# A change to a kernel

A Trainium2 kernel in raw Bass. Each change is traced through the code before it is run; then its result is given, and at the end why.

## The inputs

From the reference program:

~~~python
D_MODEL = 1024
BATCH = 1
SEQ = 1024
DEPTH = 1
N_MIXERS = 3
PLE_DIM = 256
EPS = 1e-6
ATTN_HEADS = 16
ATTN_KV_HEADS = 4
ATTN_HEAD_DIM = 64
WINDOW = 128
ATTN_BLOCK = 128
CONV_WIDTH = 31
SSM_EXPAND = 2
SSM_D_INNER = SSM_EXPAND * D_MODEL
SSM_HEAD_DIM = 64
SSM_HEADS = SSM_D_INNER // SSM_HEAD_DIM
SSM_GROUPS = 8
SSM_STATE = 128
SSM_CONV = 4
SSM_CHUNK = 128
MLP_HIDDEN = 4 * D_MODEL
kernel_name = "hybrid_swa_conformer_ssd_trunk"
~~~

The reference program's inputs, by name, type and shape:

~~~text
x: float32 [1, 1024, 1024]
p: float32 [1, 1, 1024, 256]
mix_norm_g: float32 [1, 1024]
mlp_norm_g: float32 [1, 1024]
ple_norm_g: float32 [1, 1024]
a_wqkv: float32 [1, 1024, 1536]
a_q_norm_g: float32 [1, 64]
a_k_norm_g: float32 [1, 64]
a_sinks: float32 [1, 16]
a_wo: float32 [1, 1024, 1024]
b_w_pw1: float32 [0, 1024, 2048]
b_b_pw1: float32 [0, 2048]
b_w_dw: float32 [0, 31, 1024]
b_b_dw: float32 [0, 1024]
b_ln_g: float32 [0, 1024]
b_ln_b: float32 [0, 1024]
b_w_pw2: float32 [0, 1024, 1024]
b_b_pw2: float32 [0, 1024]
c_w_in: float32 [0, 1024, 6176]
c_w_conv: float32 [0, 4, 4096]
c_b_conv: float32 [0, 4096]
c_dt_bias: float32 [0, 32]
c_A_log: float32 [0, 32]
c_D: float32 [0, 32]
c_norm_g: float32 [0, 2048]
c_w_out: float32 [0, 2048, 1024]
m_w1: float32 [1, 1024, 4096]
m_w2: float32 [1, 4096, 1024]
ple_w_proj: float32 [1, 256, 1024]
ple_w_gate: float32 [1, 1024, 1024]
~~~

## The kernel

This version passes the check below. Parts that the changes do not touch are left out, as marked.

~~~python
from contextlib import ExitStack
import concourse.bass as bass
from concourse import mybir
F32 = mybir.dt.float32
F32R = mybir.dt.float32r
ALU = mybir.AluOpType
ACT = mybir.ActivationFunctionType
AX = mybir.AxisListType
P = 128
BANK = 512
EPS = 1e-6
HI, LO = 0, 1
# ... lines 13 to 19 stand in the diff
    H = sinks.shape[0]
    QKV = wqkv.shape[1]
    KV = (QKV // HD - H) // 2
    G = H // KV
    NB = T // P
    KT = D // P
    NG = w1.shape[1] // BANK
    MT = BANK // P
    PT = p.shape[1] // P
    NC = D // BANK
    GROUPS = KV
    assert (KT, NB, G, KV, HD, NG, PT, NC) == (8, 8, 4, 4, 64, 8, 2, 2)
# ... lines 32 to 43 left out
    with ExitStack() as ctx:
        def sem(name):
            return ctx.enter_context(nc.semaphore(name))
        def sb(name, shape, dt, where=ctx):
            return where.enter_context(nc.sbuf_tensor(name, shape, dt))
# ... lines 49 to 56 left out
        ident = sb("ident", [P, P], F32)
        gq_col = sb("gq_col", [P, 1], F32)
        gq_s = sb("gq_s", [P, 1], F32)
        gk_col = sb("gk_col", [P, 1], F32)
        sink = sb("sink", [P, H], F32)
        nsink = sb("nsink", [P, H], F32)
        half = sb("half", [P, 8], F32)
        warm = sb("warm", [P, 1], F32)
# ... lines 65 to 79 stand in the diff
        xT = sb("xT", [P, 2, KT, P], F32R, in_a)
        kn = sb("kn", [P, 2 * KV * HD], F32, in_a)
        qn = sb("qn", [P, H * HD], F32, in_a)
        qT = sb("qT", [P, H, P], F32R, in_a)
# ... lines 84 to 90 stand in the diff
        xn = sb("xn", [P, D], F32, in_a)
        xb = sb("xb", [P, D], F32, in_a)
        in_a.close()
        in_b = ExitStack()
        uT = sb("uT", [P, 2, KT, T], F32R, in_b)
# ... lines 96 to 109 stand in the diff
        w1_s = WB[:].rearrange("p (s k n) -> p s k n", s=2, k=KT)
        w2_s = WA[:, 0:8192].rearrange("p (s k n) -> p s k n", s=2, k=MT)
        hid = WA[:, 8192:16384].rearrange("p (s k n) -> p s k n", s=2, k=MT)
        g1_s = WA[:, 0:8192].rearrange("p (s k n) -> p s k n", s=2, k=KT)
# ... lines 114 to 124 stand in the diff
        raw_in = [sem(f"raw_in{i}") for i in range(8)]
        ring_in = [sem(f"ring_in{i}") for i in range(2)]
# ... lines 127 to 142 left out
        x_squared = sem("x_squared")
        x_var = sem("x_var")
        x_rstd = sem("x_rstd")
# ... lines 146 to 148 left out
        xT_ready = sem("xT_ready")
        projected = {X: sem(f"{X}_projected") for X in PARTS}
        squared = {X: sem(f"{X}_squared") for X in PARTS}
        summed = {X: sem(f"{X}_summed") for X in PARTS}
        var_ready = {X: sem(f"{X}_var_ready") for X in PARTS}
        rstd_ready = {X: sem(f"{X}_rstd_ready") for X in PARTS}
        normed = {X: sem(f"{X}_normed") for X in PARTS}
        turned = {X: sem(f"{X}_turned") for X in PARTS}
        T_hi = {X: sem(f"{X}_T_hi") for X in PARTS}
        T_ready = {X: sem(f"{X}_T_ready") for X in PARTS}
        k_shifted = sem("k_shifted")
        v_staged = sem("v_staged")
        v_shifted = sem("v_shifted")
        v_hi = sem("v_hi")
        v_ready = sem("v_ready")
# ... lines 164 to 172 stand in the diff
        pT_hi = sem("pT_hi")
        pT_ready = sem("pT_ready")
# ... lines 175 to 205 left out
        def stand(eng, s, value):
            eng.wait_ge(s, value)
            if not isinstance(value, int):
                eng.sem_inc(passed, 1)
        def wait(eng, s, value):
            if not isinstance(value, int) or value > 0:
                eng.wait_ge(s, value)
        def split_to(kind, k, s):
            return {"kv": lambda: wq_kv[:, s, 2 * k:2 * k + 2, :],
                    "q0": lambda: wq_q[:, s, 2 * k:2 * k + 2, 0:BANK],
                    "q8": lambda: wq_q[:, s, 2 * k:2 * k + 2, BANK:D],
# ... lines 217 to 219 left out
                    "proj": lambda: wp_s[:, s, k, :]}[kind]()
        def shaped(raw, like):
# ... lines 222 to 227 stand in the diff
            return (ps[2], ps[3]) if odd else (ps[0], ps[1])
        @block.sync
        def _(sp):
            sp.dma_start(xb[:], x[0:P, :]).then_inc(x_in, 16)
            sp.dma_start(gain[:], mix_g.partition_broadcast(P)).then_inc(gain_in, 16)
# ... lines 233 to 239 stand in the diff
                sp.wait_ge(xn_ready, b)
# ... lines 241 to 247 stand in the diff
                sp.wait_ge(h_added, 2 * b)
                sp.dma_start(xr[:], x[bass.ds(b * P, P), :]).then_inc(xr_in, 16)
            for k in range(4):
                if k >= 2:
                    sp.wait_ge(w_split, U_W1 + k - 1)
                else:
                    sp.wait_ge(w_split, U_W1)
                sp.dma_start(ring[:, k % 2, :].rearrange("p (k n) -> p k n", k=2),
                             rows_of(w1, k, 0, BANK)).then_inc(ring_in[k % 2], 16)
                if k == 1:
                    sp.wait_ge(biased, H * NB)
                    sp.dma_start(xr[:], x[0:P, :]).then_inc(xr_in, 16)
# ... lines 260 to 292 left out
        def _(pool):
# ... lines 294 to 299 left out
            def row_norm(squares, var_sem, rstd_sem, b):
                stand(pool, squares, b + 1)
                pool.tensor_scalar(row_var[:], row_ssq[:], 1.0 / D, EPS, ALU.mult, ALU.add).then_inc(var_sem, 1)
                pool.wait_ge(var_sem, b + 1)
                pool.tensor_tensor(row_rstd[:], row_var[:], half[:, 0:1], ALU.pow).then_inc(rstd_sem, 1)
            def head_norm(X, b):
                stand(pool, summed[X], b + 1)
                pool.tensor_scalar(var[X][:], ssq[X][:], 1.0 / HD, EPS, ALU.mult, ALU.add).then_inc(var_ready[X], 1)
                pool.wait_ge(var_ready[X], b + 1)
                pool.tensor_tensor(rstd[X][:], var[X][:], half[:, 0:NH[X]], ALU.pow).then_inc(rstd_ready[X], 1)
# ... lines 310 to 321 left out
            def bias_of(h, cols, ready):
                slope = 2.0 ** (-8.0 * (h + 1) / H)
                pool.tensor_scalar(bias[:, h, cols], dist[:, cols], -slope, 1.0, ALU.mult, ALU.mult).then_inc(ready, 1)
            pool.memset(bias[:, :, 0:P], MASKED).then_inc(bias_first, 1)
# ... lines 326 to 333 stand in the diff
                stand(pool, scores_ready, 8 * b)
                copy(kT[:, :, :, 0, :].rearrange("p s v n -> p (s v) n"),
                     kT[:, :, :, 1, :].rearrange("p s v n -> p (s v) n")).then_inc(k_shifted, 1)
# ... lines 337 to 351 stand in the diff
                    shift_k(1)
# ... lines 353 to 363 stand in the diff
            body(NB - 1, last=True)
            for k in range(1, KT, 2):
                pool.wait_ge(wo_hi, k + 1)
                pool.tensor_tensor(wo_s[:, LO, k, :], wo_raw[:, k, :], wo_s[:, HI, k, :].bitcast(F32),
                                   ALU.subtract).then_inc(wo_odd, 1)
            with pool.Fori(0, 2 * NB) as b:
                row_norm(h_squared, h_var, h_rstd, b)
        @block.scalar
        def _(act):
            def hi_unit(u, kind, k, free=()):
                for s, v in free:
                    wait(act, s, v)
                if isinstance(u, int) and u < U_W1:
                    act.wait_ge(raw_in[u % 8], 16 * (u // 8 + 1))
                    raw = RES[:, u % 8, :]
                else:
                    act.wait_ge(ring_in[k % 2], (u - (U_W1 + k % 2)) * 8 + 16)
                    raw = ring[:, k % 2, :]
                dst = split_to(kind, k, HI)
                nc.scalar.activation(dst, shaped(raw, dst), ACT.Copy).then_inc(w_hi, 1)
            def wo_hi_unit(k):
                act.wait_ge(projected["q8"], NB)
                act.wait_ge(wo_in[k], 16)
                nc.scalar.activation(wo_s[:, HI, k, :], wo_raw[:, k, :], ACT.Copy).then_inc(wo_hi, 1)
            def x_squares(b):
                act.wait_ge(x_in, 16 * (b + 1))
                wait(act, xT_done, 2 * b)
                nc.scalar.activation(xn[:], xb[:], ACT.Square, accum_out=row_ssq[:]).then_inc(x_squared, 1)
            def xT_hi_half(b, hf):
                act.wait_ge(xT_done, 2 * b + (1 + hf))
                wait(act, projected["q8"], b)
                nc.scalar.activation(xT[:, HI, 4 * hf:4 * hf + 4, :], tr_bank[hf][:].rearrange("p (k n) -> p k n", k=4),
# ... lines 396 to 411 stand in the diff
                return vz[:, slot, s, HD:(2 * KV + 1) * HD].rearrange("p (v a d) -> p v a d", v=KV, a=2)[:, :, 0, :]
            def v_hi_part(b):
                act.wait_ge(v_staged, b + 1)
                if isinstance(b, int) and b == 0:
                    act.wait_ge(zeros_ready, 2)
                wait(act, v_shifted, b)
# ... lines 418 to 444 stand in the diff
                    wait(act, pv_done, t)
                    nc.scalar.activation(pT[:, HI, kt, :], pT_bank[kt][:], ACT.Copy).then_inc(pT_hi, 1)
            def attention_out(n, j):
# ... lines 448 to 451 left out
                nc.scalar.activation(dst, pv_bank[:, 0:2 * P], ACT.Copy).then_inc(attended, 1)
            def before(n, j, lag):
                return (n, j - lag) if j >= lag else (n - 1, j - lag + GROUPS)
            def body(n, first=False, last=False, x_too=True):
                for j in range(GROUPS):
                    t = 4 * n + j
                    if j == 0:
                        part_squares("q8", n)
# ... lines 460 to 478 stand in the diff
                        v_hi_part(n)
                    if not (first and j < 1):
                        pT_hi_part(t - 1)
                    if j == 1 and x_too:
# ... lines 483 to 492 left out
            def oT_hi_half(b, hf):
# ... lines 494 to 498 left out
                wait(act, wo_half, 2 * b + (hf - 1))
                src = RES[:].rearrange("p b n -> p (b n)")[:, bass.ds(b * D + hf * BANK, BANK)]
                nc.scalar.activation(oT[:, hf, HI, :], src, ACT.Copy).then_inc(oT_hi, 1)
            for col, g in ((gq_col, gq), (gk_col, gk)):
                for a in range(2):
                    act.dma_start(col[a * HD:(a + 1) * HD, :], g.rearrange("(d a) -> d a", a=1)).then_inc(consts_in, 16)
            act.dma_start(sink[:], sinks.partition_broadcast(P)).then_inc(consts_in, 16)
            act.wait_ge(half_ready, 1)
# ... lines 507 to 526 stand in the diff
            body(NB - 2, x_too=False)
            body(NB - 1, last=True, x_too=False)
# ... lines 529 to 531 left out
            def h_squares(b, summed_sem, base, bb):
                act.wait_ge(attended, NB * GROUPS)
                wait(act, uT_done, 2 * bb)
                stand(act, summed_sem, base + 2 * b + 2)
                src = RES[:].rearrange("p b n -> p (b n)")[:, bass.ds(b * D, D)]
                nc.scalar.activation(hn[:], src, ACT.Square, accum_out=row_ssq[:]).then_inc(h_squared, 1)
# ... lines 538 to 618 left out
        def _(dve):
            def lo_unit(u, kind, k):
                raw = RES[:, u % 8, :] if isinstance(u, int) and u < U_W1 else ring[:, k % 2, :]
                dst, top = split_to(kind, k, LO), split_to(kind, k, HI)
                dve.wait_ge(w_hi, u + 1)
                nc.vector.tensor_tensor(dst, shaped(raw, dst), top.bitcast(F32), ALU.subtract).then_inc(w_split, 1)
            def x_norm(b):
                dve.wait_ge(x_rstd, b + 1)
                nc.vector.scalar_tensor_tensor(out=xn[:], in0=xb[:], scalar=row_rstd[:], in1=gain[:],
                                               op0=ALU.mult, op1=ALU.mult).then_inc(xn_ready, 1)
            def xT_lo_half(b, hf):
                dve.wait_ge(xT_hi, 2 * b + (1 + hf))
                nc.vector.tensor_tensor(xT[:, LO, 4 * hf:4 * hf + 4, :], tr_bank[hf][:].rearrange("p (k n) -> p k n", k=4),
                                        xT[:, HI, 4 * hf:4 * hf + 4, :].bitcast(F32),
                                        ALU.subtract).then_inc(xT_ready, 1)
# ... lines 634 to 647 stand in the diff
                    proj_bank[X][:, 0:cols].rearrange("p (h d) -> p h d", d=HD).unsqueeze(2)
                    .to_broadcast([P, NH[X], 2, HD]),
# ... lines 650 to 668 stand in the diff
                dve.wait_ge(v_hi, b + 1)
                nc.vector.tensor_tensor(values(LO), vnext[:].rearrange("p (v d) -> p v d", v=KV),
                                        values(HI).bitcast(F32), ALU.subtract).then_inc(v_ready, 1)
            def add_bias(n, j, first):
                t, i = 4 * n + j, j % 2
                for r in range(G):
                    if r == 0:
                        if first:
                            dve.wait_ge(bias_first, 1 + H)
                        else:
                            dve.wait_ge(bias_full, G * (j + 1))
                        wait(dve, probs_turned, 2 * t - 2)
# ... lines 681 to 703 stand in the diff
                    dve.wait_ge(pT_hi, 2 * t + (1 + kt))
                    nc.vector.tensor_tensor(pT[:, LO, kt, :], pT_bank[kt][:], pT[:, HI, kt, :].bitcast(F32),
                                            ALU.subtract).then_inc(pT_ready, 1)
# ... lines 707 to 739 stand in the diff
                    if last and j == 1:
# ... lines 741 to 746 left out
            def wo_even_unit(k):
                dve.wait_ge(wo_hi, k + 1)
                nc.vector.tensor_tensor(wo_s[:, LO, k, :], wo_raw[:, k, :], wo_s[:, HI, k, :].bitcast(F32),
                                        ALU.subtract).then_inc(wo_even, 1)
            def oT_lo_half(b, hf):
                dve.wait_ge(oT_hi, 2 * b + (hf + 1))
                nc.vector.tensor_tensor(oT[:, hf, LO, :], flat[:, bass.ds(b * D + hf * BANK, BANK)],
                                        oT[:, hf, HI, :].bitcast(F32), ALU.subtract).then_inc(oT_ready, 1)
            dve.wait_ge(consts_in, 16 * 5)
            nc.vector.tensor_scalar(nsink[:], sink[:], -1.0, None, ALU.mult)
            nc.vector.tensor_scalar(gq_s[:], gq_col[:], HD ** -0.5, None, ALU.mult).then_inc(scales_ready, 1)
# ... lines 758 to 778 stand in the diff
            body(NB - 2, x_too=False)
            body(NB - 1, last=True, x_too=False)
            pT_lo_part(NB * GROUPS - 1)
            def add_attention(b, odd):
# ... lines 783 to 785 left out
                for c in range(NC):
                    nc.vector.tensor_tensor(flat[:, bass.ds(b * D + c * BANK, BANK)], ps[2 * odd + c][:],
                                            xr[:, c * BANK:(c + 1) * BANK], ALU.add).then_inc(h_added, 1)
# ... lines 789 to 825 left out
            def hid_lo_part(g, i):
                cols = slice((i // MT) * BANK, (i // MT + 1) * BANK)
# ... lines 828 to 830 left out
            def add_group(g, b, c):
                dve.wait_ge(w2_done, 16 * g + (2 * b + c + 1))
                wait(dve, h_summed, 16 * g + (2 * b + c - 15))
                cols = slice(c * BANK, (c + 1) * BANK)
# ... lines 835 to 860 left out
            def add_gated(s):
                c, b = s // NB, s % NB
                cols = slice(c * BANK, (c + 1) * BANK)
# ... lines 864 to 871 left out
            for q in range(4):
                cols = slice((q % 2) * BANK, (q % 2 + 1) * BANK)
                dve.wait_ge(eT_hi, q + 1)
                nc.vector.tensor_tensor(eT[:, LO, q // 2, cols], ps[q][:], eT[:, HI, q // 2, cols].bitcast(F32),
                                        ALU.subtract).then_inc(eT_ready, 1)
            for k in range(PT):
                lo_unit(U_PROJ + k, "proj", k)
            add_gated(0)
            add_gated(1)
            for s in range(2, NB * NC):
                if s < 6:
                    lo_unit(U_GATE1 + s - 2, "gate1", s - 2)
                add_gated(s)
        @block.tensor
        def _(pe):
# ... lines 887 to 892 stand in the diff
                        kt = 4 * hf + k
                        mm = nc.tensor.transpose(tr_bank[hf][:, k * P:(k + 1) * P], xn[:, kt * P:(kt + 1) * P], ident[:])
# ... lines 895 to 908 stand in the diff
                    for i, (s, m) in enumerate(PASSES):
                        mm = nc.tensor.matmul(proj_bank[X][:], xT[:, s, kt, :], w[:, m, kt, at:at + BANK],
                                              start=(kt == 0 and i == 0), stop=(kt == KT - 1 and i == 2))
# ... lines 912 to 944 stand in the diff
                    for m in (HI, LO):
                        mm = nc.tensor.matmul(dst, qT[:, G * j + r, :], kT[:, m, j, :, :].rearrange("p a n -> p (a n)"),
                                              start=(m == HI), stop=(m == LO))
                    if r % 2 == 1:
                        mm.then_inc(scores_ready, 1)
            def turn_probs(n, j):
                t = 4 * n + j
                pe.wait_ge(probs_ready, t + 1)
                wait(pe, pT_ready, 2 * t)
                for kt in range(2):
                    for r in range(G):
                        mm = nc.tensor.transpose(pT_bank[kt][:, pos(r) * P:(pos(r) + 1) * P],
                                                 probs[:, j % 2, r, kt * P:(kt + 1) * P], ident[:])
                    mm.then_inc(probs_turned, 1)
            def weigh_values(n, j):
# ... lines 960 to 962 left out
                wait(pe, attended, t)
                done = 0
                for kt in range(2):
                    for s, m in PASSES:
                        for odd in range(2):
                            at = 2 * HD * j + (0 if odd else HD)
                            mm = nc.tensor.matmul(pv_bank[:, 0:2 * P], vz[:, kt, s, at:at + 2 * HD],
# ... lines 970 to 972 left out
                mm.then_inc(pv_done, 1)
            def before(n, j, lag):
# ... lines 975 to 995 stand in the diff
                        weigh_values(*before(n, j, 2))
                    if not (first and j < 1):
# ... lines 998 to 1004 stand in the diff
                        pe.wait_ge(biased, H * NB)
                wait(pe, h_added, 2 * b - 2)
                for hf in range(2):
                    pe.wait_ge(oT_ready, 2 * b + (hf + 1))
                    for k in range(4):
                        for c in range(NC):
                            for i, (s, m) in enumerate(PASSES):
                                mm = nc.tensor.matmul(ps[2 * odd + c][:], oT[:, hf, s, k * P:(k + 1) * P],
                                                      wo_s[:, m, 4 * hf + k, c * BANK:(c + 1) * BANK],
                                                      start=(hf == 0 and k == 0 and i == 0),
# ... lines 1015 to 1025 stand in the diff
            body(NB - 1, last=True)
            project_out(1, True)
# ... lines 1028 to 1030 left out
            def turn_h(b, bb, banks):
                pe.wait_ge(hn_ready, bb + 1)
                if isinstance(bb, int) and bb < 2:
                    pe.wait_ge(pT_ready, 2 * NB * GROUPS)
                    pe.wait_ge(attended, NB * GROUPS)
                wait(pe, uT_ready, 2 * bb - 2)
                for hf in range(2):
                    for k in range(4):
                        kt = 4 * hf + k
                        mm = nc.tensor.transpose(banks[hf][:, k * P:(k + 1) * P], hn[:, kt * P:(kt + 1) * P], ident[:])
# ... lines 1041 to 1049 left out
            def group(g, first=False, last=False):
                for i in range(2 * MT):
# ... lines 1052 to 1060 left out
                    for kt in range(KT):
                        for q, (s, r) in enumerate(PASSES):
                            mm = nc.tensor.matmul(ps[i % 4][:], w1_s[:, s, kt, m * P:(m + 1) * P],
# ... lines 1064 to 1070 left out
                for b in range(NB):
# ... lines 1072 to 1076 left out
                    for c in range(NC):
                        a = 2 * b + c
                        wait(pe, h_summed, 16 * g + (a - 3))
                        for k in range(MT):
                            for q, (s, r) in enumerate(PASSES):
                                mm = nc.tensor.matmul(ps[4 + a % 4][:], hid[:, s, k, b * P:(b + 1) * P],
# ... lines 1083 to 1091 left out
            def gate(s):
# ... lines 1093 to 1102 left out
                for kt in range(KT):
                    for q, (u, m) in enumerate(PASSES):
                        mm = nc.tensor.matmul(ps[4 + s % 2][:], uT[:, u, kt, b * P:(b + 1) * P], w[:, m, kt, :],
                                              start=(kt == 0 and q == 0), stop=(kt == KT - 1 and q == 2))
                mm.then_inc(gate_done, 1)
            def embed(s):
# ... lines 1109 to 1113 left out
                for k in range(PT):
                    for q, (u, m) in enumerate(PASSES):
                        mm = nc.tensor.matmul(ps[6 + s % 2][:], eT[:, u, k, b * P:(b + 1) * P],
# ... lines 1117 to 1124 left out
            for q in range(4):
                for i in range(4):
                    b = (q % 2) * 4 + i
                    mm = nc.tensor.transpose(ps[q][:, i * P:(i + 1) * P], emb[:, b, (q // 2) * P:(q // 2 + 1) * P],
# ... lines 1129 to 1155 left out
~~~

## The check

Each version is built for the chip and then run in the instruction-level simulator with its race detector on. The run must end, and the outputs must be finite and agree with the reference within bounds. A version can fail by a data race, a semaphore race, a deadlock, NaN or inf, wrong values, a read of memory that it has not written, or a refusal by the build. The simulator fills memory that was never written with NaN and refuses most reads of bytes that still belong to an earlier tile.

## Change 1, to the kernel above

~~~diff
--- before.py
+++ after.py
@@ -13,7 +13,7 @@
 PASSES = ((HI, HI), (HI, LO), (LO, HI))
 MASKED = -1e30
 Q8_HEAD, Q8_TAIL = range(0, 6), range(6, 8)
-PARTS = ("kv", "q0", "q8")
+PARTS = ("q0", "k", "q8")
 def trunk_layer(nc, x, p, mix_g, mlp_g, ple_g, wqkv, gq, gk, sinks, wo, w1, w2, w_proj, w_gate, out):
     T, D = x.shape
     HD = gq.shape[0]
@@ -65,15 +65,12 @@
         row_ssq = sb("row_ssq", [P, 1], F32)
         row_var = sb("row_var", [P, 1], F32)
         row_rstd = sb("row_rstd", [P, 1], F32)
-        NH = {"kv": KV, "q0": H // 2, "q8": H // 2}
+        NH = {"k": KV, "q0": H // 2, "q8": H // 2}
         ssq = {X: sb(f"{X}_ssq", [P, NH[X]], F32) for X in PARTS}
         var = {X: sb(f"{X}_var", [P, NH[X]], F32) for X in PARTS}
         rstd = {X: sb(f"{X}_rstd", [P, NH[X]], F32) for X in PARTS}
         nmax = sb("nmax", [P, 2, G], F32)
         rmax = sb("rmax", [P, 2, G], F32)
-        dsink = sb("dsink", [P, 2, G], F32)
-        esink = sb("esink", [P, 2, G], F32)
-        esum = sb("esum", [P, 2, G], F32)
         denom = sb("denom", [P, 2, G], F32)
         rden = sb("rden", [P, 2, G], F32)
         in_a = ExitStack()
@@ -84,7 +81,7 @@
         kT = sb("kT", [P, 2, KV, 2, P], F32R, in_a)
         vnext = sb("vnext", [P, KV * HD], F32, in_a)
         vz = sb("vz", [P, 2, 2, (2 * KV + 1) * HD], F32R, in_a)
-        probs = sb("probs", [P, 2, G, 2 * P], F32, in_a)
+        probs = sb("probs", [P, 2, G, 2 * P + 1], F32, in_a)
         pT = sb("pT", [P, 2, 2, BANK], F32R, in_a)
         bias = sb("bias", [P, H, 2 * P], F32, in_a)
         dist = sb("dist", [P, 2 * P], F32, in_a)
@@ -96,14 +93,14 @@
         hn = sb("hn", [P, D], F32, in_b)
         only_b = ExitStack()
         xr = sb("xr", [P, D], F32, only_b)
+        sb("gap", [P, 2 * G], F32, only_b)
         oT = sb("oT", [P, 2, 2, BANK], F32R, only_b)
         only_b.close()
         emb = sb("emb", [P, NB, PT * P], F32, in_b)
         act_buf = sb("act_buf", [P, 2, BANK], F32, in_b)
         in_b.close()
         sig = act_buf
-        heads = {"kv": kn, "q0": qn, "q8": qn}
-        squares = {"kv": kn, "q0": qn, "q8": kn}
+        heads = {"k": kn, "q0": qn, "q8": qn}
         wq_q = WA[:].rearrange("p (s k n) -> p s k n", s=2, k=KT)
         wq_kv = WB[:].rearrange("p (s k n) -> p s k n", s=2, k=KT)
         wo_s = WA[:].rearrange("p (s k n) -> p s k n", s=2, k=KT)
@@ -114,11 +111,11 @@
         wp_s = WA[:, 8192:12288].rearrange("p (s k n) -> p s k n", s=2, k=PT)
         eT = WA[:, 12288:16384].rearrange("p (s k n) -> p s k n", s=2, k=PT)
         ps = [ctx.enter_context(nc.psum_tensor(f"bank{i}", [P, BANK], F32)) for i in range(8)]
-        proj_bank = {"kv": ps[0], "q0": ps[1], "q8": ps[0]}
+        pv_bank = ps[7]
+        proj_bank = {"k": ps[0], "q0": ps[1], "q8": ps[0]}
         score_bank = (ps[2], ps[3])
         pT_bank = (ps[4], ps[5])
         tr_bank = (ps[6], ps[1])
-        pv_bank = ps[7]
         consts_in = sem("consts_in")
         gain_in = sem("gain_in")
         x_in = sem("x_in")
@@ -164,9 +161,8 @@
         scores_ready = sem("scores_ready")
         biased = sem("biased")
         nmax_ready = sem("nmax_ready")
-        dsink_ready = sem("dsink_ready")
+        sink_placed = sem("sink_placed")
         exps_done = sem("exps_done")
-        denom_ready = sem("denom_ready")
         rden_ready = sem("rden_ready")
         probs_ready = sem("probs_ready")
         probs_turned = sem("probs_turned")
@@ -222,6 +218,8 @@
             return raw if len(like.shape) == 2 else raw.rearrange("p (k n) -> p k n", k=like.shape[1])
         def pos(r):
             return (r % 2) * 2 + r // 2
+        def turn_bank(X, hf):
+            return ps[1] if X == "q0" and hf == 1 else ps[6]
         def b_banks(odd):
             return (ps[6], ps[7]) if odd else (ps[4], ps[5])
         def d_banks(odd):
@@ -233,7 +231,7 @@
             for u in range(U_W1):
                 if u >= 8:
                     sp.wait_ge(w_split, u - 8 + 1)
-                col = (2 * BANK, 0, BANK)[u // 4]
+                col = (0, 2 * BANK, BANK)[u // 4]
                 sp.dma_start(RES[:, u % 8, :].rearrange("p (k n) -> p k n", k=2),
                              rows_of(wqkv, u % 4, col, BANK)).then_inc(raw_in[u % 8], 16)
             with sp.Fori(1, NB) as b:
@@ -241,7 +239,7 @@
                 sp.dma_start(xb[:], x[bass.ds(b * P, P), :]).then_inc(x_in, 16)
             sp.wait_ge(xn_ready, NB)
             sp.dma_start(gain[:], mlp_g.partition_broadcast(P)).then_inc(gain_in, 16)
-            sp.wait_ge(projected["kv"], NB)
+            sp.wait_ge(projected["k"], NB)
             for k in range(KT):
                 sp.dma_start(wo_raw[:, k, :], wo[k * P:(k + 1) * P, :]).then_inc(wo_in[k], 16)
             def load_residual(b):
@@ -326,8 +324,8 @@
             for h in range(H):
                 bias_of(h, slice(P, 2 * P), bias_first)
             row_norm(x_squared, x_var, x_rstd, 1)
-            head_norm("kv", 0)
             head_norm("q0", 0)
+            head_norm("k", 0)
             def copy(to, what):
                 return pool.tensor_scalar(to, what.bitcast(F32), 1.0, 1.0, ALU.mult, ALU.mult)
             def shift_k(b):
@@ -337,15 +335,29 @@
             def shift_v(b):
                 stand(pool, pv_done, 4 * b)
                 copy(vz[:, 0], vz[:, 1]).then_inc(v_shifted, 1)
+            def place_sinks(n, j):
+                t, i = 4 * n + j, j % 2
+                if not isinstance(t, int) or t >= 2:
+                    stand(pool, exps_done, t - 1)
+                pool.tensor_scalar(probs[:, i, :, 2 * P], sink[:, G * j:G * j + G], 1.0, 1.0, ALU.mult,
+                                   ALU.mult).then_inc(sink_placed, 1)
             def body(n, x_too=True, last=False):
                 head_norm("q8", n)
+                place_sinks(n, 1)
+                place_sinks(n, 2)
+                if not last:
+                    head_norm("q0", n + 1)
                 shift_v(n)
+                if x_too and not last:
+                    row_norm(x_squared, x_var, x_rstd, n + 2)
+                place_sinks(n, 3)
                 if not last:
-                    head_norm("kv", n + 1)
-                    if x_too:
-                        row_norm(x_squared, x_var, x_rstd, n + 2)
-                    head_norm("q0", n + 1)
+                    head_norm("k", n + 1)
                     shift_k(n + 1)
+                    place_sinks(n + 1, 0)
+            pool.wait_ge(consts_in, 16 * 5)
+            place_sinks(0, 0)
+            place_sinks(0, 1)
             head_norm("q8", 0)
             for j in range(GROUPS):
                 if j == 3:
@@ -353,11 +365,15 @@
                 pool.wait_ge(biased, G * (j + 1))
                 for r in range(G):
                     bias_of(G * j + r, slice(0, P), bias_full)
+                if j == 0:
+                    place_sinks(0, 2)
                 if j == 1:
-                    head_norm("kv", 1)
+                    head_norm("q0", 1)
                     row_norm(x_squared, x_var, x_rstd, 2)
+                    place_sinks(0, 3)
                 if j == 2:
-                    head_norm("q0", 1)
+                    head_norm("k", 1)
+            place_sinks(1, 0)
             with pool.Fori(1, NB - 2) as n:
                 body(n)
             body(NB - 2, x_too=False)
@@ -396,16 +412,16 @@
                                      ACT.Copy).then_inc(xT_hi, 1)
             def part_squares(X, b):
                 act.wait_ge(projected[X], b + 1)
-                if X == "kv":
+                if X == "q0":
                     wait(act, summed["q8"], b)
-                if X == "q0":
-                    wait(act, turned["q8"], 2 * b)
+                if X == "k":
+                    act.wait_ge(summed["q0"], b + 1)
                 if X == "q8":
-                    act.wait_ge(turned["kv"], b + 1)
+                    act.wait_ge(turned["k"], b + 1)
                 cols = NH[X] * HD
-                nc.scalar.activation(squares[X][:, 0:cols], proj_bank[X][:, 0:cols], ACT.Square).then_inc(squared[X], 1)
+                nc.scalar.activation(kn[:, 0:cols], proj_bank[X][:, 0:cols], ACT.Square).then_inc(squared[X], 1)
             def stage_v(b):
-                act.wait_ge(projected["kv"], b + 1)
+                act.wait_ge(projected["k"], b + 1)
                 wait(act, v_ready, b)
                 nc.scalar.activation(vnext[:], ps[0][:, KV * HD:2 * KV * HD], ACT.Copy).then_inc(v_staged, 1)
             def values(slot, s):
@@ -418,27 +434,26 @@
                 nc.scalar.activation(values(1, HI), vnext[:].rearrange("p (v d) -> p v d", v=KV),
                                      ACT.Copy).then_inc(v_hi, 1)
             def k_hi_part(b):
-                act.wait_ge(turned["kv"], b + 1)
+                act.wait_ge(turned["k"], b + 1)
                 if isinstance(b, int) and b == 0:
                     act.wait_ge(zeros_ready, 2)
                 wait(act, k_shifted, b)
                 nc.scalar.activation(kT[:, HI, :, 1, :], ps[6][:].rearrange("p (a n) -> p a n", a=KV),
-                                     ACT.Copy, scale=gk_col[:]).then_inc(T_hi["kv"], 1)
-            def q_hi_part(X, b):
-                for hf in range(2):
-                    j = (0 if X == "q0" else 2) + hf
-                    act.wait_ge(turned[X], 2 * b + (1 + hf))
-                    wait(act, scores_ready, 8 * b + (2 * j - 6))
-                    nc.scalar.activation(qT[:, G * j:G * j + G, :], tr_bank[hf][:].rearrange("p (a n) -> p a n", a=G),
-                                         ACT.Copy, scale=gq_s[:]).then_inc(T_hi[X], 1)
+                                     ACT.Copy, scale=gk_col[:]).then_inc(T_hi["k"], 1)
+            def q_hi_part(X, b, hf):
+                j = (0 if X == "q0" else 2) + hf
+                act.wait_ge(turned[X], 2 * b + (1 + hf))
+                wait(act, scores_ready, 8 * b + (2 * j - 6))
+                nc.scalar.activation(qT[:, G * j:G * j + G, :], turn_bank(X, hf)[:].rearrange("p (a n) -> p a n", a=G),
+                                     ACT.Copy, scale=gq_s[:]).then_inc(T_hi[X], 1)
             def exps(n, j):
                 t, i = 4 * n + j, j % 2
                 act.wait_ge(nmax_ready, t + 1)
+                act.wait_ge(sink_placed, t + 1)
                 for r in range(G):
-                    nc.scalar.activation(probs[:, i, r, :], probs[:, i, r, :], ACT.Exp, bias=nmax[:, i, r:r + 1],
-                                         accum_out=esum[:, i, r:r + 1])
-                act.wait_ge(dsink_ready, t + 1)
-                nc.scalar.activation(esink[:, i, :], dsink[:, i, :], ACT.Exp).then_inc(exps_done, 1)
+                    ex = nc.scalar.activation(probs[:, i, r, :], probs[:, i, r, :], ACT.Exp, bias=nmax[:, i, r:r + 1],
+                                              accum_out=denom[:, i, r:r + 1])
+                ex.then_inc(exps_done, 1)
             def pT_hi_part(t):
                 for kt in range(2):
                     act.wait_ge(probs_turned, 2 * t + (1 + kt))
@@ -460,19 +475,21 @@
                         if not last:
                             xT_hi_half(n + 1, 0)
                             xT_hi_half(n + 1, 1)
+                    if j == 2:
+                        q_hi_part("q8", n, 1)
+                    if j == 3 and not last:
+                        q_hi_part("q0", n + 1, 0)
+                        q_hi_part("q0", n + 1, 1)
+                    exps(n, j)
+                    if j == 1:
+                        if not last:
+                            part_squares("q0", n + 1)
+                        q_hi_part("q8", n, 0)
                     if j == 2 and not last:
+                        part_squares("k", n + 1)
                         stage_v(n + 1)
                     if j == 3 and not last:
                         k_hi_part(n + 1)
-                    exps(n, j)
-                    if j == 1:
-                        if not last:
-                            part_squares("kv", n + 1)
-                        q_hi_part("q8", n)
-                    if j == 2 and not last:
-                        part_squares("q0", n + 1)
-                    if j == 3 and not last:
-                        q_hi_part("q0", n + 1)
                     if not (first and j < 2):
                         attention_out(*before(n, j, 2))
                     if j == 1:
@@ -507,20 +524,21 @@
             nc.scalar.activation(warm[:], half[:, 0:1], ACT.Exp)
             x_squares(0)
             for k in range(4):
-                hi_unit(k, "kv", k)
+                hi_unit(k, "q0", k)
             xT_hi_half(0, 0)
             xT_hi_half(0, 1)
             for k in range(4):
-                hi_unit(4 + k, "q0", k)
+                hi_unit(4 + k, "kv", k)
             x_squares(1)
-            part_squares("kv", 0)
-            stage_v(0)
+            part_squares("q0", 0)
             for k in range(4):
                 hi_unit(8 + k, "q8", k)
             act.wait_ge(scales_ready, 1)
-            part_squares("q0", 0)
+            part_squares("k", 0)
+            stage_v(0)
+            q_hi_part("q0", 0, 0)
+            q_hi_part("q0", 0, 1)
             k_hi_part(0)
-            q_hi_part("q0", 0)
             body(0, first=True)
             with act.Fori(1, NB - 2) as n:
                 body(n)
@@ -634,14 +652,16 @@
             def head_sums(X, b):
                 dve.wait_ge(squared[X], b + 1)
                 cols = NH[X] * HD
-                nc.vector.tensor_reduce(ssq[X][:], squares[X][:, 0:cols].rearrange("p (h d) -> p h d", d=HD), AX.X,
+                nc.vector.tensor_reduce(ssq[X][:], kn[:, 0:cols].rearrange("p (h d) -> p h d", d=HD), AX.X,
                                         ALU.add).then_inc(summed[X], 1)
             def head_scale(X, b):
                 dve.wait_ge(rstd_ready[X], b + 1)
-                if X == "kv":
+                if X == "k":
                     dve.wait_ge(v_staged, b + 1)
                 if X == "q8":
                     dve.wait_ge(turned["q0"], 2 * b + 2)
+                if X == "q0":
+                    wait(dve, turned["q8"], 2 * b)
                 cols = NH[X] * HD
                 nc.vector.tensor_tensor(
                     heads[X][:].rearrange("p (h a d) -> p h a d", a=2, d=HD),
@@ -650,19 +670,18 @@
                     rstd[X][:].unsqueeze(2).unsqueeze(3).to_broadcast([P, NH[X], 2, HD]), ALU.mult
                 ).then_inc(normed[X], 1)
             def k_lo_part(b):
-                dve.wait_ge(T_hi["kv"], b + 1)
+                dve.wait_ge(T_hi["k"], b + 1)
                 nc.vector.scalar_tensor_tensor(
                     out=kT[:, LO, :, 1, :], in0=ps[6][:].rearrange("p (a n) -> p a n", a=KV),
                     scalar=gk_col[:], in1=kT[:, HI, :, 1, :].bitcast(F32), op0=ALU.mult,
-                    op1=ALU.subtract).then_inc(T_ready["kv"], 1)
-            def q_lo_part(X, b):
-                for hf in range(2):
-                    j = (0 if X == "q0" else 2) + hf
-                    low = qT[HD:P, G * j:G * j + G, :]
-                    dve.wait_ge(T_hi[X], 2 * b + (1 + hf))
-                    nc.vector.scalar_tensor_tensor(
-                        out=low, in0=tr_bank[hf][HD:P, :].rearrange("p (a n) -> p a n", a=G), scalar=gq_s[HD:P, :],
-                        in1=low.bitcast(F32), op0=ALU.mult, op1=ALU.subtract).then_inc(T_ready[X], 1)
+                    op1=ALU.subtract).then_inc(T_ready["k"], 1)
+            def q_lo_part(X, b, hf):
+                j = (0 if X == "q0" else 2) + hf
+                low = qT[HD:P, G * j:G * j + G, :]
+                dve.wait_ge(T_hi[X], 2 * b + (1 + hf))
+                nc.vector.scalar_tensor_tensor(
+                    out=low, in0=turn_bank(X, hf)[HD:P, :].rearrange("p (a n) -> p a n", a=G), scalar=gq_s[HD:P, :],
+                    in1=low.bitcast(F32), op0=ALU.mult, op1=ALU.subtract).then_inc(T_ready[X], 1)
             def v_lo_part(b):
                 def values(s):
                     return vz[:, 1, s, HD:(2 * KV + 1) * HD].rearrange("p (v a d) -> p v a d", v=KV, a=2)[:, :, 0, :]
@@ -681,23 +700,21 @@
                     if r % 2 == 0:
                         stand(dve, scores_ready, 2 * t + (1 + r // 2))
                     nc.vector.tensor_tensor_reduce(
-                        probs[:, i, r, :], score_bank[r // 2][:, (r % 2) * 2 * P:(r % 2 + 1) * 2 * P],
+                        probs[:, i, r, 0:2 * P], score_bank[r // 2][:, (r % 2) * 2 * P:(r % 2 + 1) * 2 * P],
                         bias[:, G * j + r, :], 1.0, 0.0, ALU.add, ALU.max, rmax[:, i, r:r + 1]).then_inc(biased, 1)
                 dve.wait_ge(biased, 4 * t + 4)
                 nc.vector.scalar_tensor_tensor(out=nmax[:, i, :], in0=rmax[:, i, :], scalar=-1.0,
                                                in1=nsink[:, G * j:G * j + G], op0=ALU.mult,
                                                op1=ALU.min).then_inc(nmax_ready, 1)
-                dve.wait_ge(nmax_ready, t + 1)
-                nc.vector.tensor_tensor(dsink[:, i, :], nmax[:, i, :], nsink[:, G * j:G * j + G],
-                                        ALU.subtract).then_inc(dsink_ready, 1)
+            def invert(n, j):
+                t, i = 4 * n + j, j % 2
+                dve.wait_ge(exps_done, t + 1)
+                nc.vector.reciprocal(rden[:, i, :], denom[:, i, :]).then_inc(rden_ready, 1)
             def scale_probs(n, j):
                 t, i = 4 * n + j, j % 2
-                dve.wait_ge(exps_done, t + 1)
-                nc.vector.tensor_tensor(denom[:, i, :], esum[:, i, :], esink[:, i, :], ALU.add).then_inc(denom_ready, 1)
-                dve.wait_ge(denom_ready, t + 1)
-                nc.vector.reciprocal(rden[:, i, :], denom[:, i, :]).then_inc(rden_ready, 1)
                 dve.wait_ge(rden_ready, t + 1)
-                nc.vector.tensor_tensor(probs[:, i], probs[:, i], rden[:, i, :].unsqueeze(2).to_broadcast([P, G, 2 * P]),
+                nc.vector.tensor_tensor(probs[:, i, :, 0:2 * P], probs[:, i, :, 0:2 * P],
+                                        rden[:, i, :].unsqueeze(2).to_broadcast([P, G, 2 * P]),
                                         ALU.mult).then_inc(probs_ready, 1)
             def pT_lo_part(t):
                 for kt in range(2):
@@ -707,33 +724,40 @@
             def body(n, first=False, last=False, x_too=True):
                 for j in range(GROUPS):
                     t = 4 * n + j
+                    if j == 0:
+                        head_sums("q8", n)
+                    if j == 2:
+                        q_lo_part("q8", n, 1)
+                    if j == 3 and not last:
+                        head_scale("k", n + 1)
                     add_bias(n, j, first)
                     if j == 0:
-                        head_sums("q8", n)
                         if not last:
                             xT_lo_half(n + 1, 0)
                             xT_lo_half(n + 1, 1)
                         head_scale("q8", n)
-                    if j == 2 and not last:
-                        head_scale("kv", n + 1)
+                    if j == 2:
+                        if not last:
+                            head_scale("q0", n + 1)
+                        if x_too:
+                            x_norm(n + 2)
                     if j == 3 and not last:
-                        head_scale("q0", n + 1)
-                        k_lo_part(n + 1)
-                    scale_probs(n, j)
+                        q_lo_part("q0", n + 1, 0)
+                        q_lo_part("q0", n + 1, 1)
+                    invert(n, j)
                     if j == 1:
                         if not last:
-                            head_sums("kv", n + 1)
-                        q_lo_part("q8", n)
+                            head_sums("q0", n + 1)
+                        q_lo_part("q8", n, 0)
+                    scale_probs(n, j)
                     if j == 2 and not last:
-                        head_sums("q0", n + 1)
+                        head_sums("k", n + 1)
                     if j == 3 and not last:
-                        q_lo_part("q0", n + 1)
+                        k_lo_part(n + 1)
                     if not (first and j < 1):
                         pT_lo_part(t - 1)
                     if j == 1:
                         v_lo_part(n)
-                    if j == 2 and x_too:
-                        x_norm(n + 2)
                     if last and j < 2:
                         for k in range(4 * j, 4 * j + 4, 2):
                             wo_even_unit(k)
@@ -758,21 +782,22 @@
             dve.wait_ge(gain_in, 16)
             x_norm(0)
             for k in range(4):
-                lo_unit(k, "kv", k)
+                lo_unit(k, "q0", k)
             xT_lo_half(0, 0)
             xT_lo_half(0, 1)
             for k in range(4):
-                lo_unit(4 + k, "q0", k)
+                lo_unit(4 + k, "kv", k)
             x_norm(1)
-            head_sums("kv", 0)
+            head_sums("q0", 0)
             for k in range(4):
                 lo_unit(8 + k, "q8", k)
                 if k == 1:
-                    head_scale("kv", 0)
-            head_sums("q0", 0)
+                    head_scale("q0", 0)
+            head_sums("k", 0)
+            q_lo_part("q0", 0, 0)
+            q_lo_part("q0", 0, 1)
+            head_scale("k", 0)
             k_lo_part(0)
-            head_scale("q0", 0)
-            q_lo_part("q0", 0)
             body(0, first=True)
             with dve.Fori(1, NB - 2) as n:
                 body(n)
@@ -887,6 +912,7 @@
             def turn_x(b):
                 pe.wait_ge(ident_ready, 1)
                 pe.wait_ge(xn_ready, b + 1)
+                wait(pe, T_ready["k"], b)
                 wait(pe, T_ready["q0"], 2 * b)
                 for hf in range(2):
                     for k in range(4):
@@ -895,14 +921,11 @@
                     mm.then_inc(xT_done, 1)
             def project(X, b, first_block=False, kts=range(KT)):
                 pe.wait_ge(xT_ready, 2 * b + 2)
-                if X == "kv":
+                if X == "k":
                     wait(pe, normed["q8"], b)
-                if X == "q0":
-                    wait(pe, T_ready["q8"], 2 * b)
                 if X == "q8":
-                    pe.wait_ge(normed["kv"], b + 1)
-                    pe.wait_ge(v_staged, b + 1)
-                w, at = {"kv": (wq_kv, 0), "q0": (wq_q, 0), "q8": (wq_q, BANK)}[X]
+                    pe.wait_ge(normed["k"], b + 1)
+                w, at = {"k": (wq_kv, 0), "q0": (wq_q, 0), "q8": (wq_q, BANK)}[X]
                 for kt in kts:
                     if first_block and kt % 2 == 0:
                         pe.wait_ge(w_split, 4 * PARTS.index(X) + kt // 2 + 1)
@@ -912,33 +935,31 @@
                 if kts[-1] == KT - 1:
                     mm.then_inc(projected[X], 1)
             def turn_k(b):
-                pe.wait_ge(normed["kv"], b + 1)
-                if isinstance(b, int) and b == 0:
-                    pe.wait_ge(xT_ready, 1)
-                wait(pe, T_ready["q8"], 2 * b - 1)
+                pe.wait_ge(normed["k"], b + 1)
+                pe.wait_ge(T_ready["q0"], 2 * b + 1)
                 for v in range(KV):
                     mm = nc.tensor.transpose(ps[6][:, v * P:(v + 1) * P], kn[:, v * P:(v + 1) * P], ident[:])
-                mm.then_inc(turned["kv"], 1)
-            def turn_q(X, b, after_x=True):
+                mm.then_inc(turned["k"], 1)
+            def turn_q(X, b, hf, after_x=True):
                 pe.wait_ge(normed[X], b + 1)
-                for hf in range(2):
-                    if X == "q0" and hf == 0:
-                        pe.wait_ge(T_ready["kv"], b + 1)
-                    if X == "q0" and hf == 1:
-                        if isinstance(b, int) and b == 0:
-                            pe.wait_ge(xT_ready, 2)
-                    if X == "q8" and after_x:
-                        pe.wait_ge(xT_ready, 2 * b + (3 + hf))
-                    if X == "q8" and not after_x:
-                        pe.wait_ge(T_ready["q0"], 2 * b + (1 + hf))
-                    for a in range(4):
-                        mm = nc.tensor.transpose(tr_bank[hf][:, a * P:(a + 1) * P],
-                                                 qn[:, (4 * hf + a) * P:(4 * hf + a + 1) * P], ident[:])
-                    mm.then_inc(turned[X], 1)
+                if X == "q0" and hf == 0:
+                    if isinstance(b, int) and b == 0:
+                        pe.wait_ge(xT_ready, 2)
+                    wait(pe, T_ready["q8"], 2 * b)
+                if X == "q8" and hf == 0:
+                    pe.wait_ge(T_ready["k"], b + 1)
+                    if after_x:
+                        pe.wait_ge(xT_ready, 2 * b + 3)
+                if X == "q8" and hf == 1:
+                    pe.wait_ge(T_ready["q8"], 2 * b + 1)
+                for a in range(4):
+                    mm = nc.tensor.transpose(turn_bank(X, hf)[:, a * P:(a + 1) * P],
+                                             qn[:, (4 * hf + a) * P:(4 * hf + a + 1) * P], ident[:])
+                mm.then_inc(turned[X], 1)
             def scores(n, j):
                 t = 4 * n + j
                 pe.wait_ge(T_ready["q0" if j < 2 else "q8"], 2 * n + (1 + j % 2))
-                pe.wait_ge(T_ready["kv"], n + 1)
+                pe.wait_ge(T_ready["k"], n + 1)
                 wait(pe, biased, 4 * t)
                 for r in range(G):
                     dst = score_bank[r // 2][:, (r % 2) * 2 * P:(r % 2 + 1) * 2 * P]
@@ -975,21 +996,24 @@
                 return (n, j - lag) if j >= lag else (n - 1, j - lag + GROUPS)
             def body(n, first=False, last=False):
                 for j in range(GROUPS):
-                    scores(n, j)
                     if j == 0:
                         project("q8", n, first_block=first, kts=Q8_TAIL)
-                        if not last:
-                            turn_x(n + 1)
+                    if j == 2:
+                        turn_q("q8", n, 1)
+                    scores(n, j)
+                    if j == 0 and not last:
+                        turn_x(n + 1)
                     if j == 1:
                         if not last:
-                            project("kv", n + 1)
-                        turn_q("q8", n, after_x=not last)
+                            project("q0", n + 1)
+                        turn_q("q8", n, 0, after_x=not last)
                     if j == 2 and not last:
-                        project("q0", n + 1)
+                        project("k", n + 1)
                     if j == 3 and not last:
+                        turn_q("q0", n + 1, 0)
+                        turn_q("q0", n + 1, 1)
+                        project("q8", n + 1, kts=Q8_HEAD)
                         turn_k(n + 1)
-                        project("q8", n + 1, kts=Q8_HEAD)
-                        turn_q("q0", n + 1)
                     if last and j == 2:
                         project_out(0, False)
                     if not (first and j < 2):
@@ -998,7 +1022,8 @@
                         turn_probs(*before(n, j, 1))
             def project_out(b, odd):
                 if isinstance(b, int) and b < 2:
-                    pe.wait_ge(T_ready["q8"], 2 * NB)
+                    pe.wait_ge(normed["q8"], NB)
+                    pe.wait_ge(T_ready["q0"], 2 * NB)
                     pe.wait_ge(wo_even, KT // 2)
                     pe.wait_ge(wo_odd, KT // 2)
                     if b == 1:
@@ -1015,11 +1040,12 @@
                                                       stop=(hf == 1 and k == 3 and i == 2))
                     mm.then_inc(wo_half, 1)
             turn_x(0)
-            project("kv", 0, first_block=True)
             project("q0", 0, first_block=True)
+            project("k", 0, first_block=True)
+            turn_q("q0", 0, 0)
+            turn_q("q0", 0, 1)
+            project("q8", 0, first_block=True, kts=Q8_HEAD)
             turn_k(0)
-            project("q8", 0, first_block=True, kts=Q8_HEAD)
-            turn_q("q0", 0)
             body(0, first=True)
             with pe.Fori(1, NB - 1) as n:
                 body(n)
~~~

### Trace

**Step 1. Hunks in order.**
- PARTS becomes ("q0","k","q8"), so every per-part semaphore and NH key renames kv to k.
- dsink, esink and esum go. probs gets a 257th column, and in_b gets "gap" [P, 2G].
- squares goes, so all three parts square into kn. pv_bank only moves.
- dsink_ready and denom_ready go; sink_placed arrives. turn_bank is new: ps[1] for q0 hf1, otherwise ps[6].
- Sync: the weight column order follows PARTS.
- Pool: place_sinks is added and the head_norm order changes.
- ACT: part_squares waits change, q_hi_part is split per half, exps runs over 257 columns into denom.
- DVE: head_scale waits, split q_lo_part, invert/scale_probs, and x_norm moved before invert.
- PE: waits and order in turn_x, project, turn_k, turn_q, body and project_out.

**Step 2. Weights at start.** `col = (0, 2 * BANK, BANK)[u // 4]` gives units 0-3 q0, 4-7 kv, 8-11 q8. ACT runs `hi_unit(k, "q0", k)`, then `hi_unit(4 + k, "kv", k)`, and DVE matches. PE waits `4 * PARTS.index(X) + kt // 2 + 1`: q0 from 1, k from 5, q8 from 9. All three agree.

**Step 3. Layout of the overlay, in floats from the common base.** in_a: xT 0, kn 2048, qn 2560, qT 3584, kT 5632, vnext 7680, vz 7936, probs 10240-12296, pT to 14344, bias to 18440, dist to 18696, xn to 19720, xb to 20744. in_b: uT to 16384, hn to 17408, xr to 18432, gap to 18440, oT to 20488. Does oT now hit bias? No: the 8-float gap compensates the 2·4 floats added to probs, and oT starts at dist. xr still lies inside bias, behind `sp.wait_ge(biased, H * NB)`. Space before the base shrinks by 96 bytes.

**Step 4. The new column of probs.** `probs[:, i, :, 2 * P]` is [P, 4] with step 257, fp32 in SBUF: legal on Pool. sink is covered by `pool.wait_ge(consts_in, 16 * 5)`: two gq, two gk and one sink DMA make 80. exps computes exp(sink + nmax) with nmax = min(-rmax, nsink), so accum_out over 257 columns is the old esum + esink. PE transposes stop at column 256 and scale_probs takes 0:2P. The value is right.

Order of placements: (0,0), (0,1), (0,2), (0,3), (1,0), then each body gives (n,1), (n,2), (n,3), (n+1,0). The count t+1 in exps therefore means tile t. Reuse: t waits exps_done t-1, which says exps t-2 is complete, the slot's last reader. For t=2 that is 1, for (5,3), t=23, it is 22. Pool may place while DVE scales or adds bias in the same slot, but the bytes are disjoint: 0:256 against 256 per head.

**Step 5. denom, rden, nmax.** Can exps(t+2) overwrite denom before invert(t) has read it? scale_probs(t) waits rden_ready t+1, which is invert's completion; nmax_ready for t+2 follows on DVE, and exps waits for it. nmax of t is rewritten only after DVE passed `exps_done, t + 1`. Both close.

**Step 6. kn and qn.** q0 squares wait summed q8 b; those q8 squares had waited turned k, so the old k heads are gone from kn. k squares wait summed q0 b+1. head_scale k follows its own sums through rstd. q8 squares wait turned k b+1. In qn, q0 waits turned q8 2b and q8 waits turned q0 2b+2. Nothing is left open.

**Step 7. PSUM ps[0] and ps[1].** project k waits normed q8 b. project q8 waits normed k b+1; the v_staged wait was removed from it, but head_scale k carries `dve.wait_ge(v_staged, b + 1)` before its increment, so the order is transitive. That wait also keeps ACT and DVE from reading ps[0] together. ps[1]: turn_x waits T_ready q0 2b; project q0 waits xT_ready 2b+2; turn_q q0 hf1 waits normed q0. The deleted T_ready q8 wait guarded a use that has moved to ps[6].

**Step 8. PSUM ps[6], middle trip n=3.** turn_x(4) waits T_ready k 4, which is k_lo_part(3). q8 hf0 waits xT_ready 9 and T_ready k 4. q8 hf1 waits T_ready q8 7. q0 hf0 of block 4 waits T_ready q8 8. turn_k(4) waits T_ready q0 9. turn_x(5) waits T_ready k 5. Every rewrite waits for the DVE read, which itself followed ACT. At b=0, q0 hf0 waits xT_ready 2 and turn_k waits T_ready q0 1. In the last block q8 hf0 skips the x wait and needs only T_ready k 8.

**Step 9. Is there a cycle at start?** PE: project q0, project k, turn_q q0 (normed q0 from DVE after lo unit 9), q8 head (normed k). DVE reaches head_scale k after q_lo q0, which needs ACT's q_hi after stage_v(0); that needs projected k, already issued on PE. Pool does q0 and then k norms, matching the order of the sums. k_lo then follows turn_k. The start drains.

**Step 10. Block 0 on Pool.** place(0,2) needs exps 0. head_norm q0 1 needs DVE j=1 sums, after invert(0,1), whose sink was placed at once. row_norm(2) needs x_squares(2) in ACT j=1. place(0,3) follows, before exps(0,3). head_norm k 1 comes after biased 12, and DVE waits for it only at j=3, after add_bias(0,2). shift_k(1) needs scores(0,3), before k_hi_part(1). No cycle.

**Step 11. Steady body.** Suspicion: does shift_v(n) sit ahead of something DVE or ACT needs first? shift_v needs pv_done 4n, made by weigh_values(n-1,3) in PE j=1, whose attended count comes from ACT j=0. head_norm q0 n+1 needs part_squares q0, which ACT issues in j=1 before v_hi_part. DVE x_norm(n+2) in j=2 waits row_norm behind shift_v, and exps(n,2) has its sink from before. head_scale k at j=3 waits place(n,3), which needs only exps(n,1). shift_k(n+1) needs scores(n,3); that needs biased through (n,2) and T_ready q8 2n+2, made at the head of DVE j=2. k_hi comes after exps(n,3) on ACT, and turn_k needs only q_lo q0 hf0, before invert(n,3). It closes.

**Step 12. qT reuse.** q_hi waits 8b+2j-6: 8b-6, 8b-4, 8b-2, 8b for j = 0 to 3, each the completion of the previous block's scores of that group.

**Step 13. End.** project_out(0) writes ps[0] and ps[1], behind normed q8 8 and T_ready q0 16. Pool's last body skips head_norm for block 8 and place(8,0). ps[6] is reused by turn_h behind attended, which follows the q8 scores. Lines that set oT's own waits and the definition of `passed` are left out.

**Step 14. Weighing.** No fault followed from the printed lines. The riskiest access is Pool's write of column 256 into a slot other engines are using; `stand(pool, exps_done, t - 1)` with the disjoint 0:2P slices closes it. The forecast is a pass, the remaining doubt being the wide reordering and unseen lines.

Verdict before the run: it passes the check (chance of passing: 82 in 100).

### Result

The version passed the check.

## Why change 1 passed

A near version read memory that it had not written, or went out of bounds:

~~~text
RuntimeError: Attempt to read data for sbuf tensor bias (id: 45) accessed memory that's potentially conflicting with
  - oT (line 48, 
~~~

From that version to this one:

~~~diff
--- before.py
+++ after.py
@@ -94,4 +94,5 @@
         only_b = ExitStack()
         xr = sb("xr", [P, D], F32, only_b)
+        sb("gap", [P, 2 * G], F32, only_b)
         oT = sb("oT", [P, 2, 2, BANK], F32R, only_b)
         only_b.close()
~~~

The change could most easily have broken in the hand-aligned overlay. `probs` grows from `2 * P` to `2 * P + 1` columns: 2·4·1 = 8 floats per partition. `bias` therefore moves from floats 14336–18432 to 14344–18440.

Counted from the same base, `uT`, `hn` and `xr` end at 16384, 17408 and 18432. Without the added line, `oT` would start at 18432, over the last 8 floats of `bias`: head 15, columns 248 to 255. `sb("gap", [P, 2 * G], F32, only_b)` is 8 floats and puts `oT` at 18440, where `dist` begins.

The near version differs only by that line, and its message names a read of `bias` against `oT`. The failing instruction is not named; `add_bias(NB - 1, 3)` is likely. In the last block PE issues `project_out(0, False)` at j = 2, behind `oT_ready`, before it issues `scores(NB - 1, 3)`, so `oT` is written before head 15's bias is last read.

Before the change the unpadded sizes made `oT` begin exactly where `bias` ended. The rule, from the code and the message, is that the bytes that tensors share must not be live in two of them at once. On the chip the near version would likely use overwritten bias values; not run.

The trace in hindsight. Step 3 decided it: it found the 8-float shift and the gap that cancels it, and its offsets recount correctly.

Step 1 is false in "in_b gets "gap"": the tensor is opened on `only_b`. Step 4's "the slot's last reader" holds for column 256 alone: `scale_probs` and PE's transposes read columns 0 to 255 of the slot after `exps`. Step 11 is false in "turn_k needs only q_lo q0 hf0": it also waits `normed["k"]` at b + 1, which DVE issues at the head of j = 3, so no cycle follows.

Step 14 ranks column 256 as the riskiest access; the near version shows the overlay was at least as tight. Step 10's place for x_squares(2) and step 13's bank for turn_h rest on left-out lines. The pass settles, for the simulator, the doubts over reordering and unseen lines.

To carry over. When a tensor in a hand-overlaid SBUF region grows, recompute the start of every later tensor in both overlays and compare each pair whose live times cross, here `oT` and `bias`.
